# A change to a kernel

A Trainium2 kernel in raw Bass. Each change is traced through the code before it is run; then its result is given, and at the end why.

## The inputs

From the reference program:

~~~python
D_MODEL = 1024
BATCH = 1
SEQ = 512
DEPTH = 1
MIX_WIDTH = D_MODEL
GLA_HEADS = 4
GLA_DV = MIX_WIDTH // 2 // GLA_HEADS
GLA_DK = GLA_DV // 2
GLA_GATE_RANK = 16
GLA_GATE_NORM = 16.0
GLA_CHUNK = 64
SWA_HEAD_DIM = 64
SWA_Q_HEADS = MIX_WIDTH // 2 // SWA_HEAD_DIM
SWA_KV_HEADS = 2
SWA_BLOCK = 128
SWA_WINDOW = 128
REL_BUCKETS = 32
REL_MAX_DIST = 128
D_FF = 4 * D_MODEL
NORM_EPS = 1e-6
COL_SIZES = (
    GLA_HEADS * GLA_DK,
    GLA_HEADS * GLA_DK,
    GLA_HEADS * GLA_DV,
    GLA_HEADS * GLA_DV,
    2 * GLA_GATE_RANK,
    SWA_Q_HEADS * SWA_HEAD_DIM,
    SWA_KV_HEADS * SWA_HEAD_DIM,
    SWA_KV_HEADS * SWA_HEAD_DIM,
)
IN_COLS = int(sum(COL_SIZES))
SPLITS = [int(s) for s in np.cumsum(COL_SIZES)[:-1]]
DEPTH_2 = 2
HEAD_DIM = 64
Q_HEADS = 8
KV_HEADS = 2
GROUP = Q_HEADS // KV_HEADS
ATTN_WIDTH = Q_HEADS * HEAD_DIM
KV_WIDTH = KV_HEADS * HEAD_DIM
WINDOW = 128
BLOCK = 128
POOL_WIDTH = D_MODEL - ATTN_WIDTH
POOL_WINDOWS = (2, 4, 8, 16)
CONV_K = 31
def setup_inputs(seed=0):
    out = dict(first_inputs(seed))
    for name, value in second_inputs(seed + 1).items():
        if name != "x":
            out[name + "_2"] = value
    return out
def setup_inputs(seed=0):
    import zlib
    import numpy as np
    out = dict(_drawn_inputs(seed))
    spreads = {}
    factors = {'gla_norm': 2.888,
     'swa_sink': 64.0,
     'norm_mix_post': 2.937,
     'norm_mlp_pre': 10.244,
     'norm_mlp_post': 13.203,
     'a_sinks_2': 24.874,
     'c_dw_b_2': 15.511,
     'c_ln_b_2': 48.02,
     'pre_norm_2': 2.671,
     'post_norm_2': 11.351,
     'b_pool_scale_2': 3.141,
     'c_ln_g_2': 18.327}
    for name, (base, spread) in spreads.items():
        noise = np.random.default_rng([zlib.crc32(name.encode()), seed]).standard_normal(out[name].shape)
        drawn = base * np.exp(spread * noise) if base else spread * noise
        out[name] = __import__('jax').numpy.asarray(drawn.astype(out[name].dtype))
    for name, factor in factors.items():
        out[name] = (out[name] * factor).astype(out[name].dtype)
    return out
~~~

## The kernel

This version passes the check below. Parts that the changes do not touch are left out, as marked.

~~~python
import numpy as np
import concourse.bass as bass
from concourse import mybir
from contextlib import ExitStack
F32 = mybir.dt.float32
F32R = mybir.dt.float32r
I32 = mybir.dt.int32
ALU = mybir.AluOpType
ACT = mybir.ActivationFunctionType
AX = mybir.AxisListType
P = 128
TOK = 512
NBLK = TOK // P
D = 1024
KT = D // P
# ... lines 16 to 23 left out
STEPS = NBLK * 4
# ... lines 25 to 130 left out
class Chain:
    def __init__(self, eng, sem):
        self.eng, self.sem, self.n, self.reg, self.per = eng, sem, 0, None, 0
    def link(self, ins):
        self.n += 1
        ins.then_inc(self.sem, 1)
        self.eng.wait_ge(self.sem, self.n if self.reg is None else self.reg * self.per + self.n)
# ... lines 138 to 142 left out
def block_kernel(nc, a, out):
    ctx = ExitStack()
    with ctx:
        top = [(nc.sbuf_base + 31) // 32 * 32]
        def at(name, shape, offset, dt=F32):
# ... lines 148 to 153 left out
        def sem(name):
            return ctx.enter_context(nc.semaphore(name))
# ... lines 156 to 168 left out
        ident, ones = ident_ones[:, 0:P], ident_ones[:, P:2 * P]
# ... lines 170 to 181 left out
        o1 = m1("o1", [P, KT, TOK])
# ... lines 183 to 192 left out
        sA = arena_alloc(late)
        bias1 = sA("bias1", [P, 8, BAND1])
        qs1 = sA("qs1", [P, 4, TOK])
        k1 = sA("k1", [P, TOK])
        k1x = sA("k1x", [P, TOK])
        v1 = sA("v1", [P, TOK])
        v1_tok = sA("v1_tok", [P, NBLK, P])
# ... lines 200 to 206 stand in the diff
        kint_f = sA("kint_f", [P, 2, TOK])
        eb = sA("eb", [P, TOK])
        gx, gl, bb = sq[:, 0, :], sq[:, 1, :], sq_sum
        gA = arena_alloc(late)
        S = gA("S", [P, 2, 2, NCH, P])
# ... lines 212 to 223 left out
        o2 = eA("o2", [P, KT, TOK])
# ... lines 225 to 233 left out
        oq2 = eA("oq2", [P, 4, P])
# ... lines 235 to 276 left out
        ps6 = ctx.enter_context(nc.psum_tensor("ps6", [P, 512], F32))
        ps7 = ctx.enter_context(nc.psum_tensor("ps7", [P, 512], F32))
        psTf = psT[:, :, :].rearrange("p a b -> p (a b)")
        def xsum(t):
            return (psT[:, 0, :], psT[:, 1, :], ps6[:, :])[t % 3]
# ... lines 282 to 318 left out
        qk_done = sem("qk_done")
        logits_done = sem("logits_done")
        negmax_done = sem("negmax_done")
        exp_done = sem("exp_done")
# ... lines 323 to 328 stand in the diff
        vaT_done = sem("vaT_done")
        vatok_done = sem("vatok_done")
        gate_ps = sem("gate_ps")
        gx_done = sem("gx_done")
# ... lines 333 to 361 left out
        gated_oq = sem("gated_oq")
# ... lines 363 to 408 left out
        block = ctx.enter_context(nc.Block())
        def qdec(d, t):
            return (qdec_f, qa)[d][:, t, :]
        def kint(d, t):
# ... lines 413 to 423 stand in the diff
        def first_steps(c):
            return [("pair", c), ("evacuate", c, 0), ("evacuate", c, 1), ("split", c + 2),
                    ("evacuate", c + 1, 0), ("evacuate", c + 1, 1), ("split", c + 3),
                    ("tile", c + 2, 0), ("tile", c + 2, 1)]
        def mixer1_steps():
            steps = first_steps(0)
            steps += [("keys_values", 0), ("split", 4), ("tile", 3, 1)]
            k = 0
            for c in (4, 5, 6, 7, 8):
                for m, half in enumerate(half_tiles(c)[:2 if c == 8 else 4]):
                    work = [half]
                    if m == 0 and c < 9:
                        work.insert(0, ("split_hi", c + 1))
                    if m == 1 and c < 9:
                        work.insert(0, ("split_lo", c + 1))
                    if c in (6, 7) and m % 2:
                        work.append(("gla_values", 2 * (c - 6) + m // 2))
                    if k >= 8 and k % 3 == 2:
# ... lines 442 to 448 stand in the diff
                      ("gla_A", 0), rest[3], ("gla_A", 1), ("gla_out", 0), rest[4],
                      ("gla_A", 2), ("gla_out", 1), ("gla_sum", 0), rest[5],
                      ("gla_A", 3), ("gla_out", 2), ("gla_sum", 1), ("attention_halves", 0),
                      ("gla_out", 3), ("gla_sum", 2)]
            return steps
        def mixer2_steps():
            steps = [("wtile", N_KV, 0), ("wsplit", N_Q, 0), ("wtile", N_KV, 1), ("wsplit", N_Q, 1),
# ... lines 456 to 459 left out
            for k in range(STEPS + 2):
                work = [halves_left[k]] if k < len(halves_left) else []
                if k in splits:
                    work.insert(0, ("wsplit",) + splits[k])
                if k in (1, 3, 5, 7):
# ... lines 465 to 480 stand in the diff
        def mixer_tile(c, j):
            e = 2 * c + j if c < 3 else (6 if c == 3 else 2 * c - 1 + j)
            return e, 2 + j if c == 1 else (0 if c == 3 else j)
        @block.sync
        def _(sp):
            def wait_slot(c):
                if isinstance(c, int) and c < 2:
                    return
                sp.wait_ge(lo_done, c - 1)
            def load(slot, w, n0, rows0=0, width=CW):
                rows = w[rows0:rows0 + D, :].rearrange("(k p) n -> p k n", p=P)
                for kk in (slice(0, KT // 2), slice(KT // 2, KT)):
                    sp.dma_start(raw[:, slot, kk, 0:width], rows[:, kk, bass.ds(n0, width)])\
                      .then_inc(raw_ready[slot], 16)
            w_in, w_out, w_up, w_down = a["w_in"][0], a["w_out"][0], a["w_up"][0], a["w_down"][0]
            for c, n0 in enumerate((QS, QS + CW, KS, ZA, QA, KA, VA, VA + CW, GA, GA + CW)):
                wait_slot(c)
                load(c % 2, w_in, n0, 0, P if n0 == ZA else CW)
                if c == 0:
                    for b in range(NBLK):
                        sp.dma_start(x_tok[:, b, :], a["x"][0, b * P:(b + 1) * P, :]).then_inc(x_in[b], 16)
            c_in, a_in = a["c_w_in_2"][0], a["a_w_in_2"][0]
            def load_chunk(n, w, parts, rows0=0):
                slot = n % 2
                if n == N_O0:
                    sp.wait_ge(lo_done, C_END)
                elif n == N_O1:
                    sp.wait_ge(tile_done[1], C_END)
                else:
                    sp.wait_ge(wtile_done, CHUNK_END[n - 2])
                rows = w[rows0:rows0 + D, :].rearrange("(k p) n -> p k n", p=P)
                for piece in ((1, 0) if n == N_O0 else (0, 1)):
                    kk = slice(4 * piece, 4 * piece + 4)
                    for at_, n0, width in parts:
                        sp.dma_start(wl[slot][:, kk, at_:at_ + width], rows[:, kk, n0:n0 + width])\
                          .then_inc(wraw[slot][piece], 16)
            def gain(dst, vector, arrived):
                sp.dma_start(dst, bass.AP(vector.tensor, vector.offset, [[0, P], [1, D]])).then_inc(arrived, 16)
            load_chunk(N_O0, w_out, ((0, 0, 512),))
            load_chunk(N_O1, w_out, ((0, 512, 512),))
            sp.wait_ge(og_done, 4)
            sp.wait_ge(Am_done, 8)
            gain(gpost[:, :], a["norm_mix_post"][0], gain_in)
            gain(gpre[:, :], a["norm_mlp_pre"][0], gain_in)
            sp.wait_ge(act_lo_done, 16)
            for b in range(NBLK):
                sp.dma_start(rt[:, b, :], a["x"][0, b * P:(b + 1) * P, :]).then_inc(x2_in[b], 16)
            for q in range(4):
                for j in range(2):
                    load_chunk(up_chunk(q, j), w_up, ((0, D * q + 512 * j, 512),))
                if q == 1:
                    sp.wait_ge(un_done, NBLK)
# ... lines 533 to 538 left out
            sp.wait_ge(uT_done, 2 * 2 * NBLK)
            sp.dma_start(sink2[:, :], bass.AP(a["a_sinks_2"].tensor, 0, [[0, P], [1, 8]])).then_inc(mix2_in, 16)
            sp.dma_start(bias2[:, :, :], a["alibi"]).then_inc(mix2_in, 16)
            sp.dma_start(pw[:, :, :], a["b_pool_w_2"][0].rearrange("g c d -> c g d")).then_inc(mix2_in, 16)
            sp.dma_start(wcnt[:, :, :], a["shapes"][:, 4 * P + TOK:4 * P + TOK + 64]
                         .rearrange("p (g n) -> p g n", g=4)).then_inc(mix2_in, 16)
            load_chunk(N_Q, a_in, ((0, AQ, 512),))
# ... lines 546 to 552 stand in the diff
            sp.wait_ge(ob_done, 4)
            gain(gpost4[:, :], a["post_norm_2"][1], gain4_in)
            conv_w = a["c_dw_w_2"]
            sp.dma_start(tap_rows[:, :], conv_w[0, :, 0, :]).then_inc(taps_in, 16)
            for m in range(PASSES):
                sp.dma_start(tap_sets[32 * m:32 * m + 32, :].rearrange("p (j c) -> p j c", j=4),
                             bass.AP(conv_w.tensor, 4 * m * D, [[32, 32], [D, 4], [1, 32]])).then_inc(taps_in, 16)
            sp.dma_start(pattern[:, :], a["shapes"][:, 4 * P + TOK + 64:4 * P + TOK + 96]).then_inc(taps_in, 16)
            def shift(t):
                sp.wait_ge(evD_done, evacs_before(TILE_AT[N_AB, 0], "D") + t + 1)
                if t >= 2:
                    sp.wait_ge(petap_done, t - 1)
                sp.dma_start(glu_dram[t], glu[:, t % 4, :]).then_inc(glu_out, 16)
                sp.wait_ge(glu_out, 16 * (t + 1))
                for j in range(4):
                    sp.dma_start(shifted[32 * j:32 * j + 32, t % 2, :, :],
# ... lines 569 to 576 left out
            sp.wait_ge(un_done, 3 * NBLK)
# ... lines 578 to 594 left out
            for b in range(NBLK):
                sp.wait_ge(res_done, 3 * NBLK + b + 1)
                sp.dma_start(out[0, b * P:(b + 1) * P, :], rt[:, b, :]).then_inc(out_done, 16)
            sp.wait_ge(out_done, 16 * NBLK)
        @block.tensor
        def _(pe):
# ... lines 601 to 631 left out
            for b in range(NBLK):
# ... lines 633 to 641 left out
                if b == 0:
                    pe.wait_ge(vec_in, 16)
                    pe.transpose(ps7[:, 0:V_N], vec_rows[:, :], ident[0:V_N, 0:V_N]).then_inc(vec_ps, 1)
            pe.wait_ge(rel_in, 2 * 16)
            pe.wait_ge(gatew_set, 1)
            pe.matmul(ps6[0:8, :], relw[:, :], hot[:, :], start=True, stop=True).then_inc(relf_ps, 1)
            def token_sums(n):
# ... lines 649 to 651 left out
                pe.matmul(ps7[:, :], ones[:, :], sq[:, 1, :], start=False, stop=True).then_inc(rsum_done, 1)
# ... lines 653 to 705 left out
            def turn_block(s, b):
                pe.wait_ge(un_done, NBLK * s + b + 1)
                for g in range(2):
# ... lines 709 to 712 left out
                    for k in range(4 * g, 4 * g + 4):
                        last = pe.transpose(psT[:, g, (k % 4) * P:(k % 4 + 1) * P], un[:, b % 2, k * P:(k + 1) * P],
                                            ident[:, :])
                    last.then_inc(uT_done, 1)
            def turn_conv(t):
# ... lines 718 to 720 left out
                for b in range(NBLK):
                    last = pe.transpose(ps7[:, b * P:(b + 1) * P], ct[:, t % 2, b * P:(b + 1) * P], ident[:, :])
# ... lines 723 to 755 left out
            def turn_hidden(b):
# ... lines 757 to 759 left out
                dst = (ps6, ps7)[b % 2]
                for k in range(4):
                    last = pe.transpose(dst[:, k * P:(k + 1) * P], zq[:, b % 2, k * P:(k + 1) * P], ident[:, :])
                last.then_inc(hT_ps, 1)
            def gla_sum(h):
# ... lines 765 to 774 stand in the diff
                pvs, keys = 16 * layer + before(layer, at, "pv"), before(layer, at, "gla_keys")
                if pvs:
                    pe.wait_ge(oq_done, pvs)
# ... lines 778 to 784 stand in the diff
                    pe.wait_ge(o_done, turns)
                if values:
                    pe.wait_ge(vatok_done, values)
                if gates:
                    pe.wait_ge(gx_done, gates)
            def mixer_step_pe(layer, step, at):
# ... lines 791 to 800 left out
                elif what == "keys_values":
# ... lines 802 to 806 left out
                    for b in range(NBLK):
                        last = pe.transpose(ps7[:, b * P:(b + 1) * P], VT[layer][:, b * P:(b + 1) * P], ident[:, :])
                    last.then_inc(vT_done, 1)
                elif what == "qk":
                    n, hp, k = i // 4, i % 4, 16 * layer + i
                    kbs, _ = window(layer, n)
# ... lines 813 to 818 left out
                    for j in range(2):
                        keys = KH[layer] if hp // 2 == j else KX[layer]
                        h64 = slice(64 * j, 64 * j + 64)
                        last = pe.matmul(acc[:, 2 + j, 0:len(kbs) * P], QH[layer][h64, hp, n * P:(n + 1) * P],
                                         keys[h64, kbs[0] * P:(kbs[-1] + 1) * P], start=True, stop=True)
                    last.then_inc(qk_done, 1)
                elif what == "transpose":
                    n, k = i // 4, 16 * layer + i
                    kbs, _ = window(layer, n)
# ... lines 828 to 830 left out
                    for b in range(len(kbs)):
                        for j in range(2):
                            last = pe.transpose(psTf[:, (2 * b + j) * P:(2 * b + j + 1) * P],
                                                LG[layer][:, i % 2, j, 1 + b * P:1 + (b + 1) * P], ident[:, :])
                    last.then_inc(pT_done, 1)
                elif what == "pv":
                    n, hp, k = i // 4, i % 4, 16 * layer + i
                    g = hp // 2
                    kbs, _ = window(layer, n)
                    pe.wait_ge(pTs_done, k + 1)
                    if i == 0:
                        pe.wait_ge(vtok_done, layer + 1)
# ... lines 843 to 863 stand in the diff
                    ps7_free(layer, at)
                    for b in range(NBLK):
                        last = pe.transpose(ps7[:, b * P:(b + 1) * P], vaf[:, i % 2, b * P:(b + 1) * P], ident[:, :])
                    last.then_inc(vaT_done, 1)
                elif what == "gla_gate":
# ... lines 869 to 872 left out
                    ps7_free(layer, at)
                    pe.matmul(ps7[:, :], gate_w[:, d, t * P:(t + 1) * P], zz[:, :], start=True, stop=True)\
                      .then_inc(gate_ps, 1)
                elif what == "gla_keys":
                    pe.wait_ge(ks_done, i + 1)
                    ps6_free(layer, at)
                    for b in range(NBLK):
                        last = pe.transpose(ps6[:, b * P:(b + 1) * P], bb[:, b * P:(b + 1) * P], ident[:, :])
                    last.then_inc(kT_done, 1)
                elif what == "gla_dS":
                    pe.wait_ge(kst_done, 4)
                    pe.wait_ge(vatok_done, 4)
                    pe.wait_ge(pTs_done, STEPS)
                    pe.wait_ge(logits_done, STEPS)
# ... lines 887 to 929 left out
                            last = pe.matmul(psT[:, bank, nn], S[h64, t, d, n, :], qdec(d, t)[h64, nn],
                                             start=False, stop=n == NCH - 1)
                    last.then_inc(og_done, 1)
                elif what == "gla_sum":
# ... lines 934 to 940 stand in the diff
                        dst = (ps6[:, :], ps7[:, :], psT[:, 0, :], psT[:, 1, :])[g]
                        pe.matmul(dst, pw[:, g, :], uu[:, g, UPAD:], start=True, stop=True).then_inc(yb_ps, 1)
            for at, step in enumerate(STEPS_OF[0]):
                mixer_step_pe(0, step, at)
# ... lines 945 to 995 left out
            for at, step in enumerate(STEPS_OF[1]):
                mixer_step_pe(1, step, at)
            pe.wait_ge(logits_done, 2 * STEPS)
# ... lines 999 to 1014 left out
            for k in range(KT):
                pe.transpose(ps6[:, k * TAPS:(k + 1) * TAPS], tap_rows[:, k * P:(k + 1) * P], ident[0:TAPS, 0:TAPS])
            pe.transpose(ps6[:, KT * TAPS:KT * TAPS + 32 * PASSES], tap_sets[:, :],
                         ident[0:32 * PASSES, 0:32 * PASSES]).then_inc(taps_ps, 1)
# ... lines 1019 to 1054 left out
        def _(pool):
            chain = Chain(pool, pool_step)
# ... lines 1057 to 1077 left out
            def mixer_step_pool(layer, step):
                what, i = step[0], step[1]
                k = 16 * layer + i
                if what == "gla_scaled":
# ... lines 1082 to 1084 left out
                    if d == 0:
                        pool.wait_ge(enb_done, i + 1)
                        pool.tensor_tensor(kint(d, t), ka[:, t, :], gx[:, :], ALU.mult).then_inc(kint_done, 1)
                    pool.wait_ge(ek_done, i + 1)
                    pool.tensor_tensor(bb[:, :], ka[:, t, :], gl[:, :], ALU.mult).then_inc(ks_done, 1)
                    if d == 1:
                        pool.wait_ge(ks_done, i + 1)
                        pool.tensor_tensor(kint(d, t), ka[:, t, :], gx[:, :], ALU.mult).then_inc(kint_done, 1)
                elif what == "gla_dS" and i == 0:
                    pool.wait_ge(vtok_done, 1)
                    pool.wait_ge(pv_done, STEPS)
# ... lines 1096 to 1123 left out
            for t in range(KT):
                if t >= 2:
                    pool.wait_ge(petap_done, t - 1)
                pool.tensor_tensor(tapw[:, t % 2, :, :].rearrange("p (m c) n -> p m c n", m=PASSES),
                                   pattern.rearrange("p (m c n) -> p m c n", m=1, c=1).to_broadcast([P, PASSES, 4, 32]),
                                   ptaps[:, :, 4 * t:4 * t + 4].rearrange("p m (c n) -> p m c n", n=1)
                                   .to_broadcast([P, PASSES, 4, 32]), ALU.mult).then_inc(tapw_done, 1)
# ... lines 1131 to 1137 left out
        def _(act):
            chain = Chain(act, act_step)
# ... lines 1140 to 1146 left out
            def split(c):
# ... lines 1148 to 1155 left out
                if isinstance(c, int) and c == 3:
                    act.activation(w_hi[:, slot, :, 0:P], raw[:, slot, :, 0:P], ACT.Copy).then_inc(hi_done, 1)
                else:
                    act.activation(w_hi[:, slot, :, :], raw[:, slot, :, :], ACT.Copy).then_inc(hi_done, 1)
# ... lines 1160 to 1177 left out
            def halves(tensor, order, wait):
                for k in order:
                    wait(act, k)
                    act.activation(act_hi[:, k, :], tensor[:, k, :], ACT.Copy).then_inc(act_hi_done, 1)
            def hi(n, piece):
                slot, kk, cols = n % 2, slice(4 * piece, 4 * piece + 4), slice(0, chunk_width(n))
                act.wait_ge(wraw[slot][piece], 16 * sum(chunk_dmas(q) for q in range(slot, n + 1, 2)))
                act.activation(wh[slot][:, kk, cols], wl[slot][:, kk, cols], ACT.Copy).then_inc(whi_done, 1)
# ... lines 1186 to 1198 left out
            def post_scale(s, b):
                act.wait_ge(half_sq, 8 * s + 4 + b + 1)
                act.wait_ge(half_bias, s + 1)
                chain.link(act.activation(ssq[:, s, 12 + b:13 + b], ssq[:, s, 4 + b:5 + b], ACT.Ln,
# ... lines 1203 to 1205 left out
            def pre_scale(s, b):
# ... lines 1207 to 1210 left out
                chain.link(act.activation(ssq[:, s, 20 + b:21 + b], ssq[:, s, 16 + b:17 + b], ACT.Ln,
# ... lines 1212 to 1214 left out
            def hi_turned(s, b):
                for g in range(2):
                    act.wait_ge(uT_done, 2 * (NBLK * s + b) + g + 1)
                    act.activation(act_hi[:, 4 * g:4 * g + 4, b * P:(b + 1) * P],
                                   psT[:, g, :].rearrange("p (k n) -> p k n", k=4), ACT.Copy).then_inc(hiT_done, 1)
# ... lines 1220 to 1233 left out
            def mixer_step_act(layer, step):
# ... lines 1235 to 1240 left out
                elif what == "keys_values":
# ... lines 1242 to 1245 left out
                    act.activation(KX[layer][64:128, :], KH[layer][0:64, :], ACT.Copy).then_inc(kx_done, 1)
                    act.activation(KX[layer][0:64, :], KH[layer][64:128, :], ACT.Copy).then_inc(kx_done, 1)
                    act.wait_ge(vT_done, layer + 1)
                    act.activation(VTOK[layer][:, :, :], ps7[:, :].rearrange("p (b n) -> p b n", b=NBLK), ACT.Copy)\
# ... lines 1250 to 1256 left out
                                       accum_out=SM[layer][:, i % 2, j, 2:3]).then_inc(exp_done, 1)
                elif what == "transpose":
                    w = len(window(layer, i // 4)[0]) * 2 * P
                    act.wait_ge(pT_done, k + 1)
                    if k >= 1:
# ... lines 1262 to 1271 stand in the diff
                                   ACT.Copy).then_inc(vatok_done, 1)
                elif what == "gla_gate":
                    d, t = i % 2, i // 2
                    act.wait_ge(gx_done, i + 1)
                    if i >= 1:
                        act.wait_ge(ks_done, i)
                    chain.link(act.activation(gl[:, :], gx[:, :], ACT.Abs))
                    chain.link(act.activation(gl[:, :], gl[:, :], ACT.Exp, scale=-1.0))
# ... lines 1280 to 1289 left out
                elif what == "gla_keys":
                    act.wait_ge(kT_done, i + 1)
                    act.activation(kst(i % 2, i // 2), ps6[:, :].rearrange("p (b n) -> p b n", b=NBLK), ACT.Copy)\
                       .then_inc(kst_done, 1)
                elif what == "gla_out":
                    act.wait_ge(og_done, i + 1)
                    act.activation(o1[:, i, :], psT[:, i % 2, :], ACT.Copy).then_inc(og_out, 1)
                    act.wait_ge(og_out, i + 1)
                    if i >= 2:
                        act.wait_ge(ogsum_done, i - 1)
                    act.activation(sq[:, i % 2, :], o1[:, i, :], ACT.Square).then_inc(ogsq_done, 1)
                elif what == "gla_sum":
# ... lines 1302 to 1313 stand in the diff
                    exp_ln_tables()
                    halves(o2, (4, 5, 6, 7), lambda e, k: e.wait_ge(ob_done, k - 3))
            def head_scale(h):
                rr = (bb, eb)[h % 2]
# ... lines 1318 to 1320 left out
                chain.link(act.activation(rr[:, :], (ps6, ps7)[h % 2][:, :], ACT.Ln, bias=eps[:, 0:1], scale=1.0 / P))
# ... lines 1322 to 1324 left out
            act.activation(vec[:, :], ps7[:, 0:V_N], ACT.Copy).then_inc(vec_done, 1)
# ... lines 1326 to 1328 left out
            act.activation(relF[:, :], ps6[0:8, :], ACT.Copy).then_inc(relf_sb, 1)
            act.wait_ge(relf_sb, 1)
            act.dma_start(relF_dram, relF[:, :].rearrange("h (r n) -> h r n", r=1).to_broadcast([8, REPEAT, TOK]))\
# ... lines 1332 to 1350 left out
            halves(o1, (0, 1, 2, 3), lambda e, k: e.wait_ge(og_gated, k + 1))
# ... lines 1352 to 1357 left out
            def hidden(e, m, dst):
                act.wait_ge(wtile_done, e + 1)
                act.activation(zr[:, m % 2, :], acc[:, TILES[e][2], :], ACT.Relu).then_inc(zr_done, 1)
                if dst is not None:
                    act.wait_ge(evD_done, evacs_before(e, "D") + 1)
                    act.activation(dst, zq[:, m % 2, :], ACT.Copy).then_inc(hhi_done, 1)
            def hi_hidden_turned(b):
                act.wait_ge(hT_ps, b + 1)
                act.activation(hid_hi[:, 0:4, b * P:(b + 1) * P],
                               (ps6, ps7)[b % 2][:, :].rearrange("p (k n) -> p k n", k=4), ACT.Copy).then_inc(hhi_done, 1)
# ... lines 1368 to 1418 left out
            def conv_out(t):
                act.wait_ge(convT_ps, t + 1)
                act.activation(convT[:, :, t * P:(t + 1) * P], ps7[:, :].rearrange("p (b n) -> p b n", b=NBLK),
                               ACT.Copy).then_inc(convT_done, 1)
# ... lines 1423 to 1428 left out
            act.activation(taps_all[:, :], ps6[:, 0:KT * TAPS + 32 * PASSES], ACT.Copy).then_inc(taps_done, 1)
# ... lines 1430 to 1489 left out
        def _(dve):
            chain = Chain(dve, dve_step)
# ... lines 1492 to 1498 left out
            def evac_scaled(c, j, bank, dst, rows=P):
                dve.wait_ge(tile_done[j], c + 1)
                dve.tensor_tensor(dst, acc[0:rows, bank, :], R[0:rows, :], ALU.mult).then_inc(evac_done, 1)
# ... lines 1502 to 1539 left out
            def half_gained(s, c, b):
# ... lines 1541 to 1544 left out
                if s == 1:
                    dve.tensor_tensor(yg[:, b, half], yg[:, b, half], gains[:, half], ALU.mult).then_inc(gain_step, 1)
# ... lines 1547 to 1552 left out
            def new_resid(s, b):
# ... lines 1554 to 1560 left out
                dve.scalar_tensor_tensor(out=rt[:, b, :], in0=yg[:, b, :], scalar=ssq[:, s, 12 + b:13 + b],
                                         in1=rt[:, b, :], op0=ALU.mult, op1=ALU.add).then_inc(res_done, 1)
            def normed(s, b):
# ... lines 1564 to 1567 left out
                dve.scalar_tensor_tensor(out=un[:, b % 2, :], in0=rt[:, b, :], scalar=ssq[:, s, 20 + b:21 + b],
                                         in1=gpre[:, :], op0=ALU.mult, op1=ALU.mult).then_inc(un_done, 1)
# ... lines 1570 to 1602 left out
            def mixer_step_dve(layer, step):
# ... lines 1604 to 1620 left out
                elif what == "softmax":
                    n, hp = i // 4, i % 4
                    kbs, b0 = window(layer, n)
                    w = len(kbs) * P
                    lg, sm = LG[layer][:, i % 2, :, :], SM[layer][:, i % 2, :, :]
# ... lines 1626 to 1633 left out
                    dve.tensor_copy(lg[:, :, 0], SINK[layer][:, 2 * hp:2 * hp + 2]).then_inc(sink_set, 1)
                    dve.scalar_tensor_tensor(out=lg[:, :, 1:1 + w], in0=acc[:, 2:4, 0:w], scalar=QSCALE,
                                             in1=BIAS[layer][:, 2 * hp:2 * hp + 2, b0:b0 + w],
                                             op0=ALU.mult, op1=ALU.add).then_inc(logits_done, 1)
                    dve.wait_ge(logits_done, k + 1)
                    dve.wait_ge(sink_set, k + 1)
                    chain.link(dve.tensor_reduce(sm[:, :, 0], lg[:, :, 0:1 + w], AX.X, ALU.max))
                    dve.tensor_scalar(sm[:, :, 1], sm[:, :, 0], -1.0, None, ALU.mult).then_inc(negmax_done, 1)
# ... lines 1642 to 1654 stand in the diff
                        dve.tensor_tensor(oq2[:, :, :], oq2[:, :, :],
                                          ga2[:, i // 4, :].rearrange("p (h n) -> p h n", h=4), ALU.mult)\
                           .then_inc(gated_oq, 1)
                elif what == "gla_gate":
                    d, t = i % 2, i // 2
# ... lines 1660 to 1663 left out
                    dve.tensor_scalar(gx[:, :], ps7[:, :], bias, None, ALU.add).then_inc(gx_done, 1)
                elif what == "gla_decay":
# ... lines 1666 to 1668 left out
                    chain.link(dve.scalar_tensor_tensor(out=gx[:, :], in0=gx[:, :], scalar=0.0, in1=gl[:, :],
# ... lines 1670 to 1674 left out
                    dve.tensor_tensor_scan(bb[:, rev], restart[:, :], gx[:, rev], 0.0, ALU.mult, ALU.add)\
# ... lines 1676 to 1679 left out
                    dve.tensor_tensor(gl[:, :].rearrange("p (n c) -> p n c", c=GLA_C),
                                      b3[:, :, end:end + 1].to_broadcast([P, NCH, GLA_C]), b3, ALU.subtract)\
                       .then_inc(dk_done, 1)
                elif what == "gla_scaled":
# ... lines 1684 to 1690 left out
                    dve.scalar_tensor_tensor(out=qdec(d, t), in0=qa[:, t, :], scalar=QSCALE, in1=eb[:, :],
                                             op0=ALU.mult, op1=ALU.mult).then_inc(qdec_done, 1)
                elif what == "gla_dS":
# ... lines 1694 to 1696 left out
                    for m in range(NCH - 1):
                        for d in range(2):
# ... lines 1699 to 1703 left out
                            else:
                                dve.wait_ge(S_done, count - 1)
                                ins = dve.scalar_tensor_tensor(out=S[:, i, d, to, :], in0=S[:, i, d, n, :],
                                                               scalar=decay[:, d, i, n:n + 1], in1=src,
                                                               op0=ALU.mult, op1=ALU.add)
                            ins.then_inc(S_done, 1)
                            count += 1
                elif what == "gla_A":
                    for d in range(2):
# ... lines 1713 to 1717 left out
                        mask = masks[:, d:d + 1, :].bitcast(I32).to_broadcast([P, NBLK, P])
# ... lines 1719 to 1722 left out
                elif what == "attention_halves":
                    lower_halves(o1, (4, 5), 1, 0)
                    lo(N_O0, 0)
                    lower_halves(o1, (6, 7), 1, 2)
                elif what == "pooled":
                    dve.wait_ge(wsum_done, i + 1)
                    dve.scalar_tensor_tensor(out=uu[:, i, UPAD:], in0=wsum[:, i % 2, UPAD:], scalar=1.0 / POOLW[i],
                                             in1=uu[:, i, UPAD:], op0=ALU.mult, op1=ALU.subtract)\
                       .then_inc(pooled_done, 1)
                elif what == "pool_out":
                    lower_halves(o2, (0, 1, 2, 3), 2, 0)
                    for g in range(4):
# ... lines 1735 to 1737 left out
                        dve.scalar_tensor_tensor(out=o2[:, 4 + g, :], in0=src, scalar=vec[:, V_PSC + g:V_PSC + g + 1],
                                                 in1=gb2[:, g, :], op0=ALU.mult, op1=ALU.mult).then_inc(ob_done, 1)
# ... lines 1740 to 1742 left out
            def gla_normed(h):
                dve.wait_ge(rr_done, h + 1)
                dve.tensor_tensor(o1[:, h, :], o1[:, h, :], (bb, eb)[h % 2][:, :], ALU.mult).then_inc(on_done, 1)
# ... lines 1746 to 1760 left out
            for h in range(4):
# ... lines 1762 to 1764 left out
                dve.scalar_tensor_tensor(out=o1[:, h, :], in0=o1[:, h, :], scalar=vec[:, V_GN:V_GN + 1],
                                         in1=ga[:, h, :], op0=ALU.mult, op1=ALU.mult).then_inc(og_gated, 1)
# ... lines 1767 to 1775 left out
            def squared(e, m):
                dve.wait_ge(zr_done, ups_before(e) + 1)
                dve.scalar_tensor_tensor(out=zq[:, m % 2, :], in0=acc[:, TILES[e][2], :], scalar=0.0,
                                         in1=zr[:, m % 2, :], op0=ALU.max, op1=ALU.mult).then_inc(evD_done, 1)
# ... lines 1780 to 1841 left out
            def y_tap(t, i):
# ... lines 1843 to 1849 left out
                else:
                    dve.wait_ge(y_step, Y_TAPS * t + i)
                    ins = dve.scalar_tensor_tensor(out=sums, in0=src, scalar=scale, in1=sums, op0=ALU.mult, op1=ALU.add)
                ins.then_inc(y_step, 1)
            def x_tap(t, i):
# ... lines 1855 to 1859 left out
                dve.scalar_tensor_tensor(out=xsum(t), in0=glu[:, t % 4, j:j + TOK], scalar=taps[:, t, j:j + 1],
                                         in1=xsum(t), op0=ALU.mult, op1=ALU.add).then_inc(x_step, 1)
# ... lines 1862 to 1895 left out
            def centred(b):
# ... lines 1897 to 1899 left out
                dve.scalar_tensor_tensor(out=convT[:, b, :], in0=convT[:, b, :], scalar=bnm[:, b, 0:1],
                                         in1=lng[:, :], op0=ALU.subtract, op1=ALU.mult).then_inc(cen_done, 1)
            def scaled(b):
# ... lines 1903 to 1907 left out
                dve.scalar_tensor_tensor(out=un[:, b % 2, :], in0=convT[:, b, :], scalar=rst[:, b:b + 1],
                                         in1=lnb[:, :], op0=ALU.mult, op1=ALU.add).then_inc(cn_done, 1)
            def product_gated(b):
                dve.wait_ge(csilu_done, b + 1)
                dve.wait_ge(evA_done, evacs_before(TILE_AT[N_GZ, b], "A") + 1)
                dve.tensor_tensor(un[:, b % 2, :], un[:, b % 2, :], gate[:, b, :], ALU.mult).then_inc(un_done, 1)
# ... lines 1914 to 1944 left out
    given.update(shapes=shape_constants(), onehot=t5_bucket_onehot(), alibi=alibi_band(),
                 vectors=vector_rows(given))
# ... lines 1947 to 1954 left out
~~~

## The check

Each version is built for the chip and then run in the instruction-level simulator with its race detector on. The run must end, and the outputs must be finite and agree with the reference within bounds. A version can fail by a data race, a semaphore race, a deadlock, NaN or inf, wrong values, a read of memory that it has not written, or a refusal by the build. The simulator fills memory that was never written with NaN and refuses most reads of bytes that still belong to an earlier tile. The race detector takes semaphore waits and drains, with what follows from them, as order. Queue order serves between TensorE's matmuls and transposes, except in the row-tile case below; on another engine it does not order a compute instruction's write after an earlier compute instruction's read, whatever the distance. It also counts as data races, when nothing orders them, two engines on one PSUM bank and 32-partition quadrant, reads included; two matmuls from different row tiles of one tiling mode into one bank and quadrant; and two Pool instructions in which different Q7 cores both read or both write the same 16 partitions, the cores being counted from each operand's start partition. A wait on an engine's compute instruction covers its earlier compute instructions. Most reads of SBUF or PSUM bytes last written under another tensor's name are refused, padding included.

## Change 1, to the kernel above

~~~diff
--- before.py
+++ after.py
@@ -200,7 +200,8 @@
         lg1 = sA("lg1", [P, 2, 2, LGW])
         pT1 = sA("pT1", [P, 3 * 2 * P])
         sm1 = sA("sm1", [P, 2, 2, 4])
-        oq1 = sA("oq1", [P, 4, P])
+        rden = sA("rden", [P, 2, P])
+        rdenT = sA("rdenT", [P, 2, P])
         sink1 = sA("sink1", [P, 8])
         vaf = sA("vaf", [P, 2, TOK])
         qdec_f = sA("qdec_f", [P, 2, TOK])
@@ -323,6 +324,9 @@
         pT_done = sem("pT_done")
         pTs_done = sem("pTs_done")
         pv_done = sem("pv_done")
+        rden_done = sem("rden_done")
+        rdT_ps = sem("rdT_ps")
+        rdT_done = sem("rdT_done")
         oq_done = sem("oq_done")
         oT_done = sem("oT_done")
         o_done = sem("o_done")
@@ -413,11 +417,11 @@
             return (kint_f, ka)[d][:, t, :]
         def kst(d, t):
             return o1[:, 2 * t + d, :].rearrange("p (b n) -> p b n", b=NBLK)
-        def attention_unit(k, work):
+        def attention_unit(k, work, layer):
             steps = [("qk", k)] if k < STEPS else []
             steps += [("transpose", k - 1)] if 1 <= k <= STEPS else []
             steps += [("softmax", k)] if k < STEPS else []
-            steps += [("turn", (k - 2) // 4)] if k >= 5 and k % 4 == 1 else []
+            steps += [("turn", (k - 2) // 4)] if layer == 1 and k >= 5 and k % 4 == 1 else []
             return steps + work + ([("pv", k - 1)] if 1 <= k <= STEPS else [])
         def half_tiles(c):
             return [("tile", c, j, h) for j in range(2) for h in range(2)]
@@ -442,7 +446,7 @@
                         work.insert(0, ("gla_keys", (k - 8) // 3))
                     if 4 <= k <= 15:
                         work.append((("gla_gate", "gla_decay", "gla_scaled")[(k - 4) % 3], (k - 4) // 3))
-                    steps += attention_unit(k, work)
+                    steps += attention_unit(k, work, 0)
                     k += 1
             rest = half_tiles(8)[2:] + half_tiles(9)
             steps += [("gla_dS", 0), rest[0], rest[1], ("wsplit", N_O0, 1), ("gla_dS", 1), rest[2],
@@ -465,16 +469,13 @@
                     work.append(("pool_window", k // 2))
                 if k in (3, 5, 8, 11):
                     work.insert(0, ("pooled", (3, 5, 8, 11).index(k)))
-                steps += attention_unit(k, work)
+                steps += attention_unit(k, work, 1)
             return steps + [("pool_out", 0)]
         def window(layer, n):
             kbs = [b for b in (range(n - 1, n + 2) if layer == 0 else range(n - 1, n + 1)) if 0 <= b < NBLK]
             return kbs, (kbs[0] - (n - 1)) * P
         LG, PT, SM, SINK, BIAS = (lg1, lg2), (pT1, pT2), (sm1, sm2), (sink1, sink2), (bias1, bias2)
-        OQ = (oq1, oq2)
         QH, KH, KX, VT, VTOK, OO = (qs1, q2), (k1, k2), (k1x, k2x), (v1, v2), (v1_tok, v2_tok), (o1, o2)
-        def o_tile(layer, hp):
-            return (4 if layer == 0 else 0) + hp
         STEPS_OF = (mixer1_steps(), mixer2_steps())
         def before(layer, at, what):
             return sum(step[0] == what for step in STEPS_OF[layer][:at])
@@ -546,7 +547,7 @@
             load_chunk(N_U, a_in, ((0, AU, 512),))
             load_chunk(N_GB, a_in, ((0, AGB, 512),))
             load_chunk(N_AO0, a["ab_w_out_2"][0], ((0, 0, 512),))
-            sp.wait_ge(o_done, 8)
+            sp.wait_ge(o_done, 4)
             gain(gpost[:, :], a["post_norm_2"][0], gain_in)
             gain(gpre[:, :], a["pre_norm_2"][1], gain_in)
             load_chunk(N_AO1, a["ab_w_out_2"][0], ((0, 512, 512),))
@@ -765,10 +766,10 @@
                 pe.wait_ge(ogsq_done, h + 1)
                 if h >= 2:
                     pe.wait_ge(rr_done, h - 1)
-                elif h == 0:
+                else:
                     pe.wait_ge(kst_done, 4)
-                else:
-                    pe.wait_ge(o_done, 4)
+                    pe.wait_ge(vatok_done, 4)
+                    pe.wait_ge(oq_done, STEPS)
                 pe.matmul((ps6, ps7)[h % 2][:, :], ones[:, :], sq[:, h % 2, :], start=True, stop=True)\
                   .then_inc(ogsum_done, 1)
             def ps6_free(layer, at):
@@ -778,7 +779,7 @@
                 if keys:
                     pe.wait_ge(kst_done, keys)
             def ps7_free(layer, at):
-                turns, values = 4 * layer + before(layer, at, "turn"), before(layer, at, "gla_values")
+                turns, values = before(layer, at, "turn"), before(layer, at, "gla_values")
                 gates = before(layer, at, "gla_gate")
                 pe.wait_ge(vtok_done, layer + 1)
                 if turns:
@@ -843,21 +844,27 @@
                     ps6_free(layer, at)
                     if k == 0:
                         pe.wait_ge(relf_sb, 1)
-                    for j in range(2):
+                    if layer == 0:
+                        pe.wait_ge(rden_done, k + 1)
+                        pe.transpose(ps6[:, P:2 * P], rden[:, i % 2, :], ident[:, :]).then_inc(rdT_ps, 1)
                         for b, kb in enumerate(kbs):
-                            last = pe.matmul(ps6[:, 64 * j:64 * j + 64],
-                                             PT[layer][:, (2 * b + j) * P:(2 * b + j + 1) * P],
-                                             VTOK[layer][:, kb, 64 * g:64 * g + 64],
-                                             start=b == 0, stop=b == len(kbs) - 1)
+                            for j in range(2):
+                                last = pe.matmul(ps6[64 * j:64 * j + 64, 0:P], VTOK[layer][:, kb, 64 * g:64 * g + 64],
+                                                 PT[layer][:, (2 * b + j) * P:(2 * b + j + 1) * P],
+                                                 start=b == 0, stop=b == len(kbs) - 1)
+                    else:
+                        for j in range(2):
+                            for b, kb in enumerate(kbs):
+                                last = pe.matmul(ps6[:, 64 * j:64 * j + 64],
+                                                 PT[layer][:, (2 * b + j) * P:(2 * b + j + 1) * P],
+                                                 VTOK[layer][:, kb, 64 * g:64 * g + 64],
+                                                 start=b == 0, stop=b == len(kbs) - 1)
                     last.then_inc(pv_done, 1)
                 elif what == "turn":
-                    if layer == 0:
-                        pe.wait_ge(oq_done, 4 * (i + 1))
-                    else:
-                        pe.wait_ge(gated_oq, i + 1)
+                    pe.wait_ge(gated_oq, i + 1)
                     ps7_free(layer, at)
                     for hp in range(4):
-                        last = pe.transpose(ps7[:, hp * P:(hp + 1) * P], OQ[layer][:, hp, :], ident[:, :])
+                        last = pe.transpose(ps7[:, hp * P:(hp + 1) * P], oq2[:, hp, :], ident[:, :])
                     last.then_inc(oT_done, 1)
                 elif what == "gla_values":
                     pe.wait_ge(evac_done, mixer_tile(6 + i // 2, i % 2)[0] + 1)
@@ -934,7 +941,7 @@
                     gla_sum(i)
                 elif what == "pool_out":
                     pe.wait_ge(mix2_in, 16 * MIX2_LOADS)
-                    pe.wait_ge(o_done, 8)
+                    pe.wait_ge(o_done, 4)
                     pe.wait_ge(vtok_done, 2)
                     for g in range(4):
                         pe.wait_ge(pooled_done, g + 1)
@@ -1262,10 +1269,14 @@
                         act.wait_ge(pv_done, k)
                     act.activation(PT[layer][:, 0:w], psTf[:, 0:w], ACT.Copy).then_inc(pTs_done, 1)
                 elif what == "turn":
-                    o0 = o_tile(layer, 0)
-                    act.wait_ge(oT_done, 4 * layer + i + 1)
-                    act.activation(OO[layer][:, o0:o0 + 4, i * P:(i + 1) * P],
+                    act.wait_ge(oT_done, i + 1)
+                    act.activation(o2[:, 0:4, i * P:(i + 1) * P],
                                    ps7[:, :].rearrange("p (h n) -> p h n", h=4), ACT.Copy).then_inc(o_done, 1)
+                elif what == "pv" and layer == 0:
+                    act.wait_ge(rdT_ps, k + 1)
+                    if k >= 2:
+                        act.wait_ge(oq_done, k - 1)
+                    act.activation(rdenT[:, i % 2, :], ps6[:, P:2 * P], ACT.Copy).then_inc(rdT_done, 1)
                 elif what == "gla_values":
                     act.wait_ge(vaT_done, i + 1)
                     act.activation(va_tok[:, :, i * P:(i + 1) * P], ps7[:, :].rearrange("p (b n) -> p b n", b=NBLK),
@@ -1302,12 +1313,12 @@
                     head_scale(i)
                 elif what == "attention_halves":
                     act.wait_ge(evac_done, E_END)
-                    halves(o1, (4, 5), lambda e, k: e.wait_ge(o_done, 4))
+                    halves(o1, (4, 5), lambda e, k: e.wait_ge(oq_done, STEPS))
                     hi(N_O0, 0)
-                    halves(o1, (6, 7), lambda e, k: e.wait_ge(o_done, 4))
+                    halves(o1, (6, 7), lambda e, k: e.wait_ge(oq_done, STEPS))
                 elif what == "pool_out":
                     act.wait_ge(wtile_done, CHUNK_END[N_GB])
-                    halves(o2, (0, 1, 2, 3), lambda e, k: e.wait_ge(o_done, 8))
+                    halves(o2, (0, 1, 2, 3), lambda e, k: e.wait_ge(o_done, 4))
                     for h in range(4):
                         act.wait_ge(evD_done, evacs_before(TILE_AT[N_GB, h], "D") + 1)
                         act.activation(gb2[:, h, :], gb2[:, h, :], ACT.Silu).then_inc(silu2_done, 1)
@@ -1642,13 +1653,23 @@
                 elif what == "pv":
                     dve.wait_ge(exp_done, 2 * (k + 1))
                     sm = SM[layer][:, i % 2, :, :]
-                    chain.link(dve.reciprocal(sm[:, :, 3:4], sm[:, :, 2:3]))
-                    dve.wait_ge(pv_done, k + 1)
-                    if i % 4 == 0 and k >= 4:
-                        dve.wait_ge(oT_done, k // 4)
-                    dve.tensor_tensor(OQ[layer][:, i % 4, :].rearrange("p (j d) -> p j d", j=2),
-                                      ps6[:, 0:P].rearrange("p (j d) -> p j d", j=2),
-                                      sm[:, :, 3:4].to_broadcast([P, 2, 64]), ALU.mult).then_inc(oq_done, 1)
+                    if layer == 0:
+                        if k >= 2:
+                            dve.wait_ge(pv_done, k - 1)
+                        dve.reciprocal(rden[:, i % 2, :].rearrange("p (j d) -> p j d", j=2),
+                                       sm[:, :, 2:3].to_broadcast([P, 2, 64])).then_inc(rden_done, 1)
+                        dve.wait_ge(pv_done, k + 1)
+                        dve.wait_ge(rdT_done, k + 1)
+                        dve.tensor_tensor(o1[:, 4 + i % 4, (i // 4) * P:(i // 4 + 1) * P], ps6[:, 0:P], rdenT[:, i % 2, :],
+                                          ALU.mult).then_inc(oq_done, 1)
+                    else:
+                        chain.link(dve.reciprocal(sm[:, :, 3:4], sm[:, :, 2:3]))
+                        dve.wait_ge(pv_done, k + 1)
+                        if i % 4 == 0 and i >= 4:
+                            dve.wait_ge(oT_done, i // 4)
+                        dve.tensor_tensor(oq2[:, i % 4, :].rearrange("p (j d) -> p j d", j=2),
+                                          ps6[:, 0:P].rearrange("p (j d) -> p j d", j=2),
+                                          sm[:, :, 3:4].to_broadcast([P, 2, 64]), ALU.mult).then_inc(oq_done, 1)
                     if layer == 1 and i % 4 == 3:
                         dve.wait_ge(oq_done, k + 1)
                         dve.wait_ge(evA_done, evacs_before(TILE_AT[N_GA, i // 4], "A") + 1)
~~~

### Trace

1. The hunks in order:
   - Arena: `oq1` [P,4,P] leaves; `rden` and `rdenT`, each [P,2,P], enter.
   - Semaphores `rden_done`, `rdT_ps` and `rdT_done` are added.
   - `attention_unit` takes `layer`; "turn" is emitted only for layer 1. Both callers pass it.
   - `OQ` and `o_tile` are removed.
   - sync: the wait `o_done` 8 becomes 4.
   - `gla_sum`: for h 0 and 1 it waits `kst_done` 4, `vatok_done` 4, `oq_done` STEPS.
   - `ps7_free`: turns are no longer offset by 4.
   - PE "pv", layer 0: waits `rden_done`, transposes `rden` into ps6[:, P:2P], then runs matmuls into two partition halves of ps6[:, 0:P]. Layer 1 is as before.
   - PE "turn" is layer 1 only; "pool_out" waits `o_done` 4.
   - ACT: "turn" simplified; new "pv" for layer 0 copies ps6[:, P:2P] to `rdenT`. The halves wait on `oq_done` STEPS or `o_done` 4.
   - DVE "pv", layer 0: reciprocal into `rden`, then ps6 times `rdenT` into o1 tiles 4 to 7. Layer 1 uses `oq2`.

2. Space. `oq1` took 4*128*4 = 2048 bytes per partition. `rden` and `rdenT` take 1024 each, 2048 together. Offsets of the later tensors stay as they were.

3. Counts of turns. Layer 0 emitted 4 turns (k = 5, 9, 13, and 17 if reached); now it emits none. In layer 1, k = 5, 9, 13, 17 give turns 0 to 3, so `oT_done` and `o_done` reach 4. ACT waits `oT_done` i+1 = 1..4. DVE waits `oT_done` i//4 for i = 4, 8, 12, giving 1, 2, 3. sync, PE "pool_out" and ACT "pool_out" wait 4. These agree, and `ps7_free` counts only the layer's own turns, which in layer 0 is zero.

4. `oq_done`. Each pv of either layer adds 1. `ps6_free` waits 16*layer + earlier pvs. In layer 0 at k = 7 that is 7, met once DVE's multiply 6 has finished. STEPS = 16 is reached after layer 0's last pv. `gla_sum` 0 overwrites ps6 after 16 multiplies and four kst copies; `gla_sum` 1 overwrites ps7 after four `vatok` copies. Gate reads of ps7 feed the key copies covered by `kst_done` 4. These closings hold.

5. Could the new handshake hang? For k = 0, DVE waits `exp_done` 2, runs the reciprocal and raises `rden_done` to 1. PE, waiting for 1, transposes and raises `rdT_ps` to 1, then runs the matmuls and raises `pv_done`. ACT waits `rdT_ps` 1 and raises `rdT_done` to 1. DVE waits `pv_done` 1 and `rdT_done` 1, then multiplies. For k = 7, DVE's early wait is `pv_done` 6 and ACT's is `oq_done` 6, both about step 5. For k = 15 they are 14. The printed waits close no cycle.

6. Slot reuse. `rden` slot k%2 is last read by transpose k-2. `pv_done` k-1 is raised by the last matmul of step k-2, and a wait on an engine's compute instruction covers its earlier compute instructions, so that read is ordered before the write. `rdenT` slot k%2 is last read by multiply k-2, raising `oq_done` to k-1, which ACT waits for. At k = 0 and 1 neither slot has an earlier reader. Both are written under their own names before being read, all 128 columns: the reciprocal broadcasts [P,2,1] to [P,2,64].

7. Values. `PT` holds transposed probabilities: partition key, column query. With lhsT = `VTOK[..64g..]` [128,64], the output is [64 channels, 128 queries], at partitions 64j. `rden` has head j's reciprocal in columns 64j..64j+63, so its transpose has rows 64j.. equal to 1/sum per query. The product is the normalised output already turned, stored at o1 tile 4+hp, block n. This matches what the removed turn gave.

8. Do the interleaved accumulations spoil each other? Order is b outer, j inner. j = 0 writes partitions 0 to 63, quadrants 0 and 1; j = 1 writes quadrants 2 and 3. By the Trainium skill's PSUM page a first matmul clears bits over the bank times the quadrants it writes, and groups in different quadrants are independent. With three key blocks, starts occur at b = 0 only for each half. Clearing bits does not alter the transpose's data in columns 128 to 255. All matmuls contract over 128 rows, so there are no differing row tiles.

9. Does anything hold PE off ps6 while ACT reads it? The PE lines are `pe.transpose(ps6[:, P:2 * P], rden[:, i % 2, :], ident[:, :]).then_inc(rdT_ps, 1)` and then at once `last = pe.matmul(ps6[64 * j:64 * j + 64, 0:P], ...)`. No wait stands between them. ACT does `act.wait_ge(rdT_ps, k + 1)`, for k >= 2 also `oq_done` k-1, then `act.activation(rdenT[:, i % 2, :], ps6[:, P:2 * P], ACT.Copy)`.
   At k = 0: the transpose raises `rdT_ps` to 1, releasing ACT; PE goes on with matmuls b = 0, j = 0 and 1, then b = 1 (window of block 0 is kbs [0,1]). ACT's read covers all four quadrants of ps6's bank; the matmuls write the same bank in all four. The columns differ, 128..255 against 0..127, but the PSUM page states that disjoint columns of one bank and quadrant still collide, and the check counts this.

10. Is there an indirect order? ACT would need `pv_done` k+1 before its read; it waits only `rdT_ps` k+1 and `oq_done` k-1, both met before those matmuls. PE would need `rdT_done` before them; no PE line in this branch waits on it. `rdT_done` is waited for only by DVE, before the multiply. That multiply protects the next step through `ps6_free`, but not the matmuls of the same step. At k = 7 and k = 15 the same pair stands open. The branch is printed in full.

11. DVE's own ps6 read waits both `pv_done` k+1 and `rdT_done` k+1, so DVE neither meets PE's writes nor ACT's read. The operands are legal: fp32 PSUM read with one PSUM input, and ACT writes SBUF.

12. Weighing: space, counts, slots, accumulation and arithmetic close. The ACT copy of ps6 columns 128..255 against the PE pv matmuls in the same bank is unordered from the first layer 0 pv on, sixteen times over. The forecast is a PSUM bank conflict reported as a data race, first at k = 0.

Verdict before the run: it fails with a data race (chance of passing: 4 in 100).

### Result

The version failed with a data race.

~~~text
PsumBankConflict: PSUM bank conflict (core 0): Activation READ(ps6) and the earlier PE WRITE(ps6) both use PSUM bank 6, partitions 0-31, and nothing orders them: the earlier instruction is PE instruction #244 and engine Activation is only synchronized with PE instructions through #241.
Prior Instruction I-681 :  PE Matmult out=[dt.float32@ps6_set:[[512, 64], [1, 128]]] in=[dt.float32@pT1_78_set+256:[[768, 128], [1, 128]], dt.float32@v1_tok_76_set+128:[[512, 128], [1, 64]]] start_tensor_calc=False stop_tensor_calc=True tile_size=(128, 64) tile_position=(0, 0) 
Current Instruction I-6109 : ACT Activation wait:S[rdT_ps]>=1 out=[dt.float32@rdenT_81_set:[[256, 128], [1, 128]]] in=[dt.float32@ps6_set+128:[[512, 128], [1, 128]], 0, 1, 0] func=ActivationFunctionType.Copy  update:S[rdT_done]++1
~~~

## Trying a fix

Step 9 found this fault and step 10 found no indirect order. I-6109, the rdenT copy from `ps6_set+128`, waits `rdT_ps` 1, which leaves Activation synchronized only through PE #241; I-681, PE #244, is the block 1 matmul on partitions 0 to 63, bank 6. The matmuls need `rdT_done` k + 1 first.

~~~diff
--- before.py
+++ after.py
@@ -848,4 +848,5 @@
                         pe.wait_ge(rden_done, k + 1)
                         pe.transpose(ps6[:, P:2 * P], rden[:, i % 2, :], ident[:, :]).then_inc(rdT_ps, 1)
+                        pe.wait_ge(rdT_done, k + 1)
                         for b, kb in enumerate(kbs):
                             for j in range(2):
~~~

The wait puts each ACT copy between the transpose and the matmuls; `ps6_free` then covers the DVE multiply. No cycle appears: ACT needs only `rdT_ps` k + 1, raised before the PE wait, and `oq_done` k - 1 from older multiplies. Counts and space stay. The remaining risk is a hidden fault in left-out lines: `o1` tiles 4 to 7 are now written from the first unit on, and the arena after `late` may reuse the `rden` bytes. Chance of passing: 82 in 100.

The patched version passed the check.

The pass confirms that the copy and the matmuls of one step lacked an order; the patched version was not run on a chip. The patch cures the fault and keeps the whole change. It gives up the overlap of ACT's copy with the same step's matmuls. "from the first unit on" is off by one: `[("pv", k - 1)] if 1 <= k <= STEPS` puts the first write in the second unit. The forecast's worry about `late` was a guess at left-out lines.

## Why change 1 failed

Two engines may not access one PSUM bank and 32-partition quadrant unordered, reads included. The rule comes from the check; the Trainium skill's PSUM page agrees that a TensorE write and a ScalarE read collide there. Before the change DVE alone read the pv result, and `ps6_free` held the next write. A chip is open to harm: that page reports `PSUM_COLLISION` (status 1004) and mostly wrong data for the colliding reader.

The trace in hindsight. The forecast was right. Step 9 decided it by setting the same step's matmuls against ACT's copy, and step 10 excluded an indirect order; both hold. The patched version keeps the interleaved matmuls, the reciprocal layout and the slot waits, so the check found no failure in what steps 6, 7 and 8 closed. No second fault showed.

To carry over. When a new transpose shares a PSUM bank with matmuls that PE issues after it, check that another engine's read of the transpose is ordered against those matmuls by bank and 32-partition quadrant. Disjoint columns do not separate them.
